# A change to a kernel

A Trainium2 kernel in Tile. Each change is traced through the code before it is run; then its result is given, and at the end why.

## The inputs

From the reference program:

~~~python
D_MODEL = 1024
BATCH = 1
SEQ = 1024
DEPTH = 1
D_CONV = D_MODEL
CONV_A_WIDTH = 31
D_RNN = 1536
N_RNN_HEADS = 16
RNN_HEAD_DIM = D_RNN // N_RNN_HEADS
CONV_B_WIDTH = 4
LRU_C = 8.0
D_FF = 4 * D_MODEL
EPS = 1e-6
SPLITS = (D_CONV, D_CONV, D_RNN, D_RNN, D_MODEL, D_MODEL)
D_IN = sum(SPLITS)
CHUNK = 64
GROUP_W = 512
N_GROUPS = 3
D_MIX = N_GROUPS * GROUP_W
H_A = 4
DH_A = GROUP_W // H_A
CONV_K = 4
POOL_WINDOWS = (2, 4, 8, 16)
N_POOL = len(POOL_WINDOWS)
DC_B = GROUP_W // N_POOL
H_C = 4
DH_C = GROUP_W // H_C
N_MEM = 256
_SIZES = (2 * GROUP_W, GROUP_W, GROUP_W, GROUP_W, 2 * H_A, GROUP_W, GROUP_W, GROUP_W, GROUP_W)
N_IN = sum(_SIZES)
_OFFS = tuple(int(v) for v in np.cumsum(_SIZES)[:-1])
_drawn_inputs = setup_inputs
def setup_inputs(seed=0):
    out = dict(first_inputs(seed))
    for name, value in second_inputs(seed + 1).items():
        if name != "x":
            out[name + "_2"] = value
    return out
def setup_inputs(seed=0):
    import zlib
    import numpy as np
    out = dict(_drawn_inputs(seed))
    spreads = {}
    factors = {'g_mix': 4.681,
     'conv_a_b': 3.622,
     'ln_g': 16.255,
     'ln_b': 26.858,
     'b_rg_a': 8.0,
     'b_rg_x': 8.0,
     'g_mlp': 3.041,
     'conv_b_2': 40.015,
     'mem_norm_g_2': 8.0,
     'mlstm_norm_g_2': 4.378,
     'pool_scale_2': 4.824}
    for name, (base, spread) in spreads.items():
        noise = np.random.default_rng([zlib.crc32(name.encode()), seed]).standard_normal(out[name].shape)
        drawn = base * np.exp(spread * noise) if base else spread * noise
        out[name] = __import__('jax').numpy.asarray(drawn.astype(out[name].dtype))
    for name, factor in factors.items():
        out[name] = (out[name] * factor).astype(out[name].dtype)
    return out
~~~

## The kernel

This version passes the check below.

~~~python
from contextlib import ExitStack
import numpy as np
import concourse.bass as bass
import concourse.tile as tile
from concourse import mybir
F32 = mybir.dt.float32
F32R = mybir.dt.float32r
AF = mybir.ActivationFunctionType
ALU = mybir.AluOpType
AX = mybir.AxisListType
P = 128
S = 1024
HALF = 512
D = 1024
EPS = 1e-6
KC = D // P
N_RNN = 16
HEAD = 96
N_MEM = 256
SCALE = 128.0 ** -0.5
V_COLS = (
    ("g_mix", 8), ("b_in", 56), ("conv_a_b", 8), ("ln_g", 8), ("ln_b", 8),
    ("conv_b_b", 12), ("b_rg_a", 16), ("b_rg_x", 16), ("lam", 16), ("g_mlp", 8),
    ("norm_g_2", 8), ("conv_b_2", 8), ("mlstm_norm_g_2", 4), ("pool_scale_2", 4),
    ("mem_norm_g_2", 8), ("g_final", 8), ("final_norm_g_2", 8), ("conv_a_w", 8 * 31), ("conv_b_w", 12 * 4), ("conv_w_2", 8 * 4),
    ("gate_b", 1), ("inv_count", 16),
)
V_OFF = {}
_o = 0
for _n, _c in V_COLS:
    V_OFF[_n] = _o
    _o += _c
V_TOTAL = _o
RNN_ORDER = np.concatenate([np.concatenate([np.arange(HEAD) + (4 * g + j) * HEAD, np.arange(32) + (4 * g + 3) * HEAD + 32 * j])
                            for g in range(4) for j in range(3)])
IN_ORDER = np.concatenate([np.arange(2048), 2048 + RNN_ORDER, 3584 + RNN_ORDER, np.arange(5120, 7168)])
class Act:
    def __init__(self, n):
        self.n = n
        self.h = {}
        self.l = {}
    def H(self, hf, k):
        return self.h[hf, k // 2][:, k % 2, :]
    def L(self, hf, k):
        return self.l[hf, k // 2][:, k % 2, :]
class Builder:
    def __init__(self, nc, tc, io, out):
        self.nc, self.tc, self.io, self.out = nc, tc, io, out
        self.n = 0
    def name(self, s):
        self.n += 1
        return f"{s}_{self.n}"
    def page(self, tag, dt=F32, shape=(P, S)):
        return self.pages.tile(list(shape), dt, tag=tag, name=self.name(tag))
    def roll(self, dt=F32, shape=(P, S)):
        return self.rolls.tile(list(shape), dt, tag="roll", name=self.name("roll"))
    def tmp(self, tag, dt=F32, shape=(P, HALF)):
        return self.tmps[tag].tile(list(shape), dt, tag=tag, name=self.name(tag))
    def load(self, src, tag="ld"):
        t = self.tmp(tag)
        self.nc.sync.dma_start(t, src)
        return t
    def small(self, shape=(P, 1), tag="small"):
        return self.smalls.tile(list(shape), F32, tag=tag, name=self.name(tag))
    def psum(self, shape=(P, HALF), tag="pm"):
        return self.psums[tag].tile(list(shape), F32, tag=tag, name=self.name(tag))
    def vec(self, name, i=0, n=1):
        o = V_OFF[name] + i
        return self.pv[:, o:o + n]
    def urgent(self):
        return self.tc.high_priority(offset=URGENT)
    def weight(self, src, cols=1024):
        nc = self.nc
        with self.tc.high_priority(offset=W_AHEAD):
            st = self.wst.tile([P, cols], F32, tag="wst", name=self.name("wst"))
            nc.sync.dma_start(st, src)
            h = self.wh.tile([P, cols], F32R, tag="wh", name=self.name("wh"))
            nc.scalar.activation(h, st, AF.Copy)
            l = self.wl.tile([P, cols], F32R, tag="wl", name=self.name("wl"))
            nc.vector.tensor_tensor(l, st, h.bitcast(F32), ALU.subtract)
        return h, l
    def mm3(self, ps, terms, ordered=False):
        n = len(terms) * 3
        i = 0
        if ordered:
            for aH, aL, bH, bL in terms:
                for a, b in ((aL, bH), (aH, bL), (aH, bH)):
                    self.nc.tensor.matmul(ps, a, b, start=i == 0, stop=i == n - 1)
                    i += 1
            return
        for aH, aL, bH, bL in terms:
            for a, b in ((aL, bH), (aH, bL)):
                self.nc.tensor.matmul(ps, a, b, start=i == 0, stop=i == n - 1)
                i += 1
        for aH, aL, bH, bL in terms:
            self.nc.tensor.matmul(ps, aH, bH, start=i == 0, stop=i == n - 1)
            i += 1
    def split(self, srcap, H, L):
        self.nc.scalar.activation(H, srcap, AF.Copy)
        self.nc.vector.tensor_tensor(L, srcap, H.bitcast(F32), ALU.subtract)
    def ct(self, w, act, hf, ordered=False):
        h, l = w
        ps = self.psum()
        self.mm3(ps, [(h[:, k * P:(k + 1) * P], l[:, k * P:(k + 1) * P], act.H(hf, k), act.L(hf, k))
                      for k in range(KC)], ordered)
        return ps
    def act_pages(self, act, hf, pr, tag):
        act.h[hf, pr] = self.page(f"{tag}h{hf}{pr}", F32R, (P, 2, HALF))
        act.l[hf, pr] = self.page(f"{tag}l{hf}{pr}", F32R, (P, 2, HALF))
    def ext_pages(self, act, hf, pr, e):
        act.h[hf, pr] = self.page(f"e{e}", F32R, (P, 2, HALF))
        act.l[hf, pr] = self.page(f"e{e + 2}", F32R, (P, 2, HALF))
    def square_sum(self, acc, x, scale=1.0, eng=None):
        nc = self.nc
        sq = self.tmp("row" if acc is None else "c", shape=(P, x.shape[-1]))
        nc.scalar.activation(sq, x, AF.Square, scale=scale)
        if acc is None:
            return sq
        (eng or nc.vector).tensor_tensor(acc, acc, sq, ALU.add)
        return acc
    def spread(self, acc, const):
        n = acc.shape[-1]
        h, l = self.tmp("c", F32R, (P, n)), self.tmp("c", F32R, (P, n))
        self.split(acc, h, l)
        ps = self.psum((P, n), "pa")
        self.nc.tensor.matmul(ps, const, l, start=True, stop=False)
        self.nc.tensor.matmul(ps, const, h, start=False, stop=True)
        return ps
    def rsqrt(self, v, eps, tag="c", out=None):
        nc, V = self.nc, self.nc.vector
        n = v.shape[-1]
        y, t = self.tmp(tag, shape=(P, n)), self.tmp(tag, shape=(P, n))
        if eps:
            nc.scalar.activation(y, v, AF.Ln, bias=self.epsc if eps == EPS else self.eps2c)
        else:
            nc.scalar.activation(y, v, AF.Ln)
        nc.scalar.activation(y, y, AF.Exp, scale=-0.5)
        if eps:
            V.scalar_tensor_tensor(t, v, eps, y, ALU.add, ALU.mult)
        else:
            V.tensor_tensor(t, v, y, ALU.mult)
        V.scalar_tensor_tensor(t, t, -0.5, y, ALU.mult, ALU.mult)
        out = y if out is None else out
        V.scalar_tensor_tensor(out, t, 1.5, y, ALU.add, ALU.mult)
        return out
    def scaled(self, act, hf, xs, g, rs, tag="act"):
        for k in range(KC):
            if k % 2 == 0:
                self.act_pages(act, hf, k // 2, tag)
            t = self.tmp("c")
            self.nc.vector.scalar_tensor_tensor(t, xs[k], g[:, k:k + 1], rs, ALU.mult, ALU.mult)
            self.split(t, act.H(hf, k), act.L(hf, k))
    def setup(self):
        nc = self.nc
        c = self.consts
        self.pv = c.tile([P, V_TOTAL], F32, name="pv")
        nc.sync.dma_start(self.pv, self.io["pv"])
        self.ident = c.tile([P, P], F32, name="ident")
        nc.gpsimd.memset(self.ident, 0.0)
        nc.gpsimd.affine_select(self.ident, self.ident, pattern=[[-1, P]], compare_op=ALU.not_equal, fill=1.0,
                                base=0, channel_multiplier=1)
        self.epsc = c.tile([P, 1], F32, name="epsc")
        nc.gpsimd.memset(self.epsc, EPS)
        self.eps2c = c.tile([P, 1], F32, name="eps2c")
        nc.gpsimd.memset(self.eps2c, EPS * EPS)
        ones = self.tmp("c", shape=(P, P))
        nc.gpsimd.memset(ones, 1.0)
        for n, f in (("mean_d", 1.0 / D), ("mean_h", 1.0 / P), ("ones_r", 1.0)):
            t = c.tile([P, P], F32R, name=n)
            nc.scalar.activation(t, ones, AF.Copy, scale=f)
            setattr(self, n, t)
        self.gg = c.tile([P, KC], F32, name="gg")
        nc.vector.tensor_tensor(self.gg, self.vec("g_final", 0, KC), self.vec("norm_g_2", 0, KC), ALU.mult)
    def softplus_lam(self):
        nc, V = self.nc, self.nc.vector
        lam = self.vec("lam", 0, N_RNN)
        c = self.consts
        def t(n):
            return c.tile([P, N_RNN], F32, name=n)
        ab, y, w, w2, acc, rec = t("sp_ab"), t("sp_y"), t("sp_w"), t("sp_w2"), t("sp_acc"), t("sp_rec")
        nc.scalar.activation(ab, lam, AF.Abs)
        nc.scalar.activation(y, ab, AF.Exp, scale=-1.0)
        V.tensor_scalar(rec, y, 2.0, None, ALU.add)
        V.reciprocal(rec, rec)
        V.tensor_tensor(w, y, rec, ALU.mult)
        V.tensor_tensor(w2, w, w, ALU.mult)
        V.tensor_scalar(acc, w2, 1.0 / 19.0, 1.0 / 17.0, ALU.mult, ALU.add)
        for k in range(7, 0, -1):
            V.tensor_tensor(acc, acc, w2, ALU.mult)
            V.tensor_scalar(acc, acc, 1.0 / (2 * k + 1), None, ALU.add)
        V.tensor_tensor(acc, acc, w2, ALU.mult)
        V.tensor_scalar(acc, acc, 1.0, None, ALU.add)
        V.tensor_tensor(acc, acc, w, ALU.mult)
        V.tensor_scalar(ab, lam, -1.0, 0.0, ALU.mult, ALU.max)
        V.scalar_tensor_tensor(acc, acc, 2.0, ab, ALU.mult, ALU.add)
        self.sp8 = t("sp8")
        V.tensor_scalar(self.sp8, acc, 8.0, None, ALU.mult)
        self.nsp8 = t("nsp8")
        V.tensor_scalar(self.nsp8, acc, -8.0, None, ALU.mult)
    def norm1(self):
        nc, V = self.nc, self.nc.vector
        self.h = Act(KC)
        self.raw = Act(KC)
        x = [self.page(f"x{k}") for k in range(KC)]
        g = self.vec("g_mix", 0, KC)
        self.a_first = {}
        rs = []
        for hf in range(2):
            sl = slice(hf * HALF, (hf + 1) * HALF)
            acc = None
            for k in range(KC):
                xk = x[k][:, sl]
                nc.sync.dma_start(xk, self.io["x"][k][:, sl])
                if k % 2 == 0:
                    th, tl = (f"e{k // 2}", f"e{4 + k // 2}") if hf == 0 else (f"acth1{k // 2}", f"actl1{k // 2}")
                    self.raw.h[hf, k // 2] = self.page(th, F32R, (P, 2, HALF))
                    self.raw.l[hf, k // 2] = self.page(tl, F32R, (P, 2, HALF))
                H, L = self.raw.H(hf, k), self.raw.L(hf, k)
                nc.scalar.activation(H, xk, AF.Copy, scale=g[:, k:k + 1])
                V.scalar_tensor_tensor(L, xk, g[:, k:k + 1], H.bitcast(F32), ALU.mult, ALU.subtract)
                acc = self.square_sum(acc, xk)
            t = self.tmp("row")
            self.rsqrt(self.spread(acc, self.mean_d), EPS, out=t)
            rs.append(t)
            self.branch_a_raw(hf, rs[hf])
            if hf == 0:
                self.scaled(self.h, 0, [t[:, sl] for t in x], g, rs[0])
        self.scaled(self.h, 1, [t[:, sl] for t in x], g, rs[1])
    def branch_a_raw(self, hf, rs):
        nc, V = self.nc, self.nc.vector
        sl = slice(hf * HALF, (hf + 1) * HALF)
        for c in range(2):
            if hf == 0:
                wv = self.weight(self.io["w_in"][c])
                wg = self.weight(self.io["w_in"][8 + c])
                self.a_first[c] = (wv, wg, self.roll())
            wv, wg, u = self.a_first[c]
            psg = self.ct(wg, self.raw, hf, c == 0 and hf == 0)
            sg = self.tmp("b")
            V.tensor_tensor(sg, psg, rs, ALU.mult)
            nc.scalar.activation(sg, sg, AF.Sigmoid, bias=self.vec("b_in", 8 + c))
            psv = self.ct(wv, self.raw, hf, c == 0 and hf == 0)
            t = self.tmp("b")
            V.tensor_tensor(t, psv, rs, ALU.mult)
            V.scalar_tensor_tensor(u[:, sl], t, self.vec("b_in", c), sg, ALU.add, ALU.mult)
    def branch_a_pair(self, c0):
        nc = self.nc
        us = [self.page(f"e{4 + c}") if c < 4 else self.roll() for c in (c0, c0 + 1)]
        ws = [(self.weight(self.io["w_in"][c]), self.weight(self.io["w_in"][8 + c])) for c in (c0, c0 + 1)]
        for hf in range(2):
            sl = slice(hf * HALF, (hf + 1) * HALF)
            for c, u, (wv, wg) in zip((c0, c0 + 1), us, ws):
                psg = self.ct(wg, self.h, hf)
                sg = self.tmp("b")
                nc.scalar.activation(sg, psg, AF.Sigmoid, bias=self.vec("b_in", 8 + c))
                psv = self.ct(wv, self.h, hf)
                nc.vector.scalar_tensor_tensor(u[:, sl], psv, self.vec("b_in", c), sg, ALU.add, ALU.mult)
        for c, u in zip((c0, c0 + 1), us):
            self.uc[c] = self.page(f"e{c}")
            self.conv_a(c, u, self.uc[c])
    def conv_a(self, c, u, uc):
        V = self.nc.vector
        def w(s):
            return self.vec("conv_a_w", c * 31 + 30 - s)
        step = CONV_STEP
        for s in range(31):
            with self.tc.high_priority(offset=-step * s):
                if s == 0:
                    self.nc.scalar.activation(uc, u, AF.Identity, scale=w(0), bias=self.vec("conv_a_b", c))
                else:
                    V.scalar_tensor_tensor(uc[:, s:], u[:, :S - s], w(s), uc[:, s:], ALU.mult, ALU.add)
    def branch_b_in(self, c, j, v_d):
        nc, V = self.nc, self.nc.vector
        w = self.weight(self.io["w_in"][16 + c])
        xb = self.page("x6")
        for hf in range(2):
            ps = self.ct(w, self.h, hf)
            nc.scalar.activation(xb[:, hf * HALF:(hf + 1) * HALF], ps, AF.Identity, bias=self.vec("b_in", 16 + c))
        v = self.page("x7")
        def wt(s):
            return self.vec("conv_b_w", c * 4 + 3 - s)
        nc.scalar.activation(v, xb, AF.Identity, scale=wt(0), bias=self.vec("conv_b_b", c))
        for s in range(1, 4):
            V.scalar_tensor_tensor(v[:, s:], xb[:, :S - s], wt(s), v[:, s:], ALU.mult, ALU.add)
        for hf in range(2):
            nc.sync.dma_start(v_d[hf][32 * j:32 * j + 32, :], v[HEAD:P, hf * HALF:(hf + 1) * HALF])
        vh = self.page(f"x{j}", F32R)
        vl = self.page(f"x{3 + j}", F32R)
        self.split(v, vh, vl)
        return vh, vl
    def branch_b(self, g, filler):
        nc, V, A, G = self.nc, self.nc.vector, self.nc.scalar, self.nc.gpsimd
        hv = (slice(0, HALF), slice(HALF, S))
        rows = slice(0, HEAD)
        v_d = [self.tmp("ld") for _ in range(2)]
        vs = [self.branch_b_in(3 * g + j, j, v_d) for j in range(3)]
        filler()
        w = self.weight(self.io["w_rg"][g])
        extra = []
        for hf in range(2):
            h, l = self.tmp("row", F32R), self.tmp("row", F32R)
            self.split(v_d[hf][rows, :], h[rows, :], l[rows, :])
            extra.append((h, l))
        gl_d = [self.tmp("c") for _ in range(2)]
        for n in range(4):
            hd = 4 * g + n
            src = [(vs[n][0][rows, sl], vs[n][1][rows, sl]) if n < 3 else (extra[hf][0][rows, :], extra[hf][1][rows, :])
                   for hf, sl in enumerate(hv)]
            gate, a, m, gl = [], [], [], []
            for hf in range(2):
                for i, bname in ((0, "b_rg_a"), (1, "b_rg_x")):
                    ps = self.psum(tag="pa")
                    o = slice((2 * n + i) * P, (2 * n + i + 1) * P)
                    self.mm3(ps, [(w[0][rows, o], w[1][rows, o], *src[hf])])
                    t = self.tmp("a")
                    A.activation(t[rows, :], ps[rows, :], AF.Sigmoid, bias=self.vec(bname, hd)[rows, :])
                    gate.append(t)
            for hf in range(2):
                t = self.tmp("a")
                A.activation(t[rows, :], gate[2 * hf][rows, :], AF.Exp, scale=self.nsp8[rows, hd:hd + 1])
                a.append(t)
            for hf in range(2):
                r = gate[2 * hf][rows, :]
                A.activation(r, r, AF.Tanh, scale=self.sp8[rows, hd:hd + 1])
            for hf in range(2):
                t = self.tmp("c")
                A.activation(t[rows, :], a[hf][rows, :], AF.Square)
                V.scalar_tensor_tensor(gate[2 * hf][rows, :], t[rows, :], 1.0, gate[2 * hf][rows, :], ALU.add, ALU.mult)
                m.append(gate[2 * hf])
            for hf in range(2):
                A.activation(m[hf][rows, :], m[hf][rows, :], AF.Sqrt)
            V.memset(m[0][rows, 0:1], 1.0)
            if n < 3:
                c = 3 * g + n
                wgb = self.weight(self.io["w_in"][28 + c])
                for hf in range(2):
                    psb = self.ct(wgb, self.h, hf)
                    t = self.tmp("b")
                    b = self.vec("b_in", 28 + c)
                    with self.urgent():
                        A.activation(t[rows, :], psb[rows, :], AF.Gelu_apprx_tanh, bias=b[rows, :])
                        A.activation(gl_d[hf][32 * n:32 * n + 32, :], psb[HEAD:P, :], AF.Gelu_apprx_tanh, bias=b[HEAD:P, :])
                    gl.append(t)
            else:
                gl = gl_d
            prev = None
            for hf in range(2):
                r, i_, gt = (self.tmp('c')[rows, :] if n < 3 else None), gate[2 * hf + 1][rows, :], gl[hf][rows, :]
                if n < 3:
                    G.tensor_tensor(r, src[hf][0].bitcast(F32), src[hf][1].bitcast(F32), ALU.add)
                else:
                    r = v_d[hf][rows, :]
                G.tensor_tensor(i_, i_, r, ALU.mult)
                V.tensor_tensor(i_, i_, m[hf][rows, :], ALU.mult)
                V.tensor_tensor_scan(i_, a[hf][rows, :], i_, 0.0 if prev is None else prev[:, HALF - 1:HALF], ALU.mult, ALU.add)
                prev = i_
                G.tensor_tensor(gt, gt, i_, ALU.mult)
                if n < 3:
                    nc.sync.dma_start(self.p_dram[3 * g + n][hf][0:HEAD, :], gt)
                else:
                    for j in range(3):
                        nc.sync.dma_start(self.p_dram[3 * g + j][hf][HEAD:P, :], gl[hf][32 * j:32 * j + 32, :])
    def sig_chunk(self, c, hfs=(0, 1), w=None):
        nc = self.nc
        w = w or self.weight(self.io["w_in"][40 + c])
        for hf in hfs:
            ps = self.ct(w, self.h, hf)
            t = self.tmp("b")
            nc.scalar.activation(t, ps, AF.Sigmoid, bias=self.vec("b_in", 40 + c))
            nc.sync.dma_start(self.sig_dram[c][hf], t)
        return w
    def ln_stats(self, hf):
        nc, V, A = self.nc, self.nc.vector, self.nc.scalar
        sl = slice(hf * HALF, (hf + 1) * HALF)
        acc = self.tmp("row")
        V.tensor_tensor(acc, self.uc[0][:, sl], self.uc[1][:, sl], ALU.add)
        for c in range(2, 8):
            V.tensor_tensor(acc, acc, self.uc[c][:, sl], ALU.add)
        pm = self.spread(acc, self.mean_d)
        acc = None
        for c in range(8):
            x = self.uc[c][:, sl]
            V.tensor_tensor(x, x, pm, ALU.subtract)
            acc = self.square_sum(acc, x)
        rstd = self.rsqrt(self.spread(acc, self.mean_d), EPS)
        for c in range(8):
            x = self.uc[c][:, sl]
            V.tensor_tensor(x, x, rstd, ALU.mult)
            A.activation(x, x, AF.Silu, scale=self.vec("ln_g", c), bias=self.vec("ln_b", c))
    def ln_apply(self, hf):
        sl = slice(hf * HALF, (hf + 1) * HALF)
        for c in range(8):
            if c % 2 == 0:
                self.act_pages(self.u, hf, c // 2, "act")
            self.split(self.uc[c][:, sl], self.u.H(hf, c), self.u.L(hf, c))
    def mixer_in(self):
        self.uc = {}
        n_s = (0, 2, 4, 8, 12)
        for r in range(4):
            if r == 0:
                for c in range(2):
                    self.uc[c] = self.page(f"e{c}")
                    self.conv_a(c, self.a_first[c][2], self.uc[c])
            if r < 3:
                self.branch_a_pair(2 * r + 2)
            sig = list(range(n_s[r], n_s[r + 1]))
            self.branch_b(r, lambda: [self.sig_chunk(c) for c in sig[:2]])
            for c in sig[2:]:
                self.sig_chunk(c)
        self.u = Act(KC)
        for hf in range(2):
            self.ln_stats(hf)
        ws = [self.sig_chunk(12 + i, (0,)) for i in range(4)]
        self.ln_apply(0)
        for i in range(4):
            self.sig_chunk(12 + i, (1,), ws[i])
        self.ln_apply(1)
    def load_split(self, act, hf, srcs, first, tag, ld="ld"):
        for i, src in enumerate(srcs):
            k = first + i
            if k % 2 == 0:
                if k < 8:
                    self.act_pages(act, hf, k // 2, tag)
                else:
                    self.ext_pages(act, hf, k // 2, hf * 4 + k // 2 - 4)
            t = self.load(src, ld)
            self.split(t, act.H(hf, k), act.L(hf, k))
    def mixer_out(self):
        nc, V, A = self.nc, self.nc.vector, self.nc.scalar
        m1 = [None] * 8
        ws = {}
        def ya(c, hf):
            if c not in ws:
                ws[c] = self.weight(self.io["w_a_out"][c])
            if m1[c] is None:
                m1[c] = self.page(f"x{c}")
            sg = self.load(self.sig_dram[c][hf])
            ps = self.ct(ws[c], self.u, hf)
            V.tensor_tensor(m1[c][:, hf * HALF:(hf + 1) * HALF], ps, sg, ALU.mult)
        for b in range(2):
            for hf in range(2):
                for c in range(4 * b, 4 * b + 4):
                    ya(c, hf)
        p = Act(12)
        mx = Act(8)
        for hf in range(2):
            self.load_p(p, hf)
        for pr in range(4):
            w0 = self.weight(self.io["w_b_out"][3 * pr])
            w1 = self.weight(self.io["w_b_out"][3 * pr + 1])
            w2 = self.weight(self.io["w_b_out"][3 * pr + 2])
            for hf in range(2):
                for j, w in ((0, w0), (1, w1)):
                    c = 2 * pr + j
                    sg = self.load(self.sig_dram[8 + c][hf])
                    ps = self.psum()
                    terms = [(w[0][:, k * P:(k + 1) * P], w[1][:, k * P:(k + 1) * P], p.H(hf, k), p.L(hf, k))
                             for k in range(8)]
                    o = j * 512
                    terms += [(w2[0][:, o + k * P:o + (k + 1) * P], w2[1][:, o + k * P:o + (k + 1) * P],
                               p.H(hf, 8 + k), p.L(hf, 8 + k)) for k in range(4)]
                    self.mm3(ps, terms)
                    t = self.tmp("b")
                    V.tensor_tensor(t, ps, sg, ALU.mult)
                    ms = m1[c][:, hf * HALF:(hf + 1) * HALF]
                    V.tensor_tensor(ms, ms, t, ALU.add)
        for hf in range(2):
            for c in range(8):
                if c % 2 == 0:
                    self.act_pages(mx, hf, c // 2, "act")
                self.split(m1[c][:, hf * HALF:(hf + 1) * HALF], mx.H(hf, c), mx.L(hf, c))
        return mx
    def load_p(self, p, hf):
        self.load_split(p, hf, [self.p_dram[c][hf] for c in range(12)], 0, "act", "a")
    def out_proj(self, mx):
        nc, V = self.nc, self.nc.vector
        self.x1 = [None] * 8
        h2 = Act(KC)
        acc = [None, None]
        for b in range(2):
            ws = [self.weight(self.io["w_o"][4 * b + i]) for i in range(4)]
            for hf in range(2):
                sl = slice(hf * HALF, (hf + 1) * HALF)
                for i in range(4):
                    c = 4 * b + i
                    if hf == 0:
                        self.x1[c] = self.page(f"x{c}")
                    xr = self.load(self.io["x"][c][:, sl])
                    ps = self.ct(ws[i], mx, hf)
                    V.tensor_tensor(self.x1[c][:, sl], ps, xr, ALU.add)
                    acc[hf] = self.square_sum(acc[hf], self.x1[c][:, sl])
                if b == 1:
                    rs = self.rsqrt(self.spread(acc[hf], self.mean_d), EPS)
                    self.scaled(h2, hf, [t[:, sl] for t in self.x1], self.vec("g_mlp", 0, KC), rs)
        return h2
    def ct4(self, w, j, act, hf, first=0, cols=slice(0, HALF)):
        ps = self.psum((P, cols.stop - cols.start))
        h, l = w
        self.mm3(ps, [(h[:, j * HALF + k * P:j * HALF + (k + 1) * P], l[:, j * HALF + k * P:j * HALF + (k + 1) * P],
                       act.H(hf, first + k)[:, cols], act.L(hf, first + k)[:, cols]) for k in range(4)])
        return ps
    def mlp(self, h2):
        nc, V, A = self.nc, self.nc.vector, self.nc.scalar
        h3 = Act(KC)
        for e in range(8):
            if e == 6:
                self.mem = self.mem_norm()
            f = Act(4)
            ws = [self.weight(self.io["w_1"][4 * e + i]) for i in range(4)]
            for hf in range(2):
                for pr in range(2):
                    self.ext_pages(f, hf, pr, hf * 4 + pr)
                for i in range(4):
                    ps = self.ct(ws[i], h2, hf, e == 0 and i == 0)
                    t = self.tmp("b")
                    with self.urgent():
                        A.activation(t, ps, AF.Relu)
                    t2 = self.tmp("b")
                    V.tensor_tensor(t2, t, t, ALU.mult)
                    self.split(t2, f.H(hf, i), f.L(hf, i))
            w2 = [self.weight(self.io["w_2"][4 * e + i]) for i in range(4)]
            for hf in range(2):
                sl = slice(hf * HALF, (hf + 1) * HALF)
                acc1 = acc2 = None
                for c in range(8):
                    ps = self.ct4(w2[c // 2], c % 2, f, hf)
                    x = self.x1[c][:, sl]
                    with self.urgent():
                        V.tensor_tensor(x, ps, x, ALU.add)
                    if e == 7:
                        acc1 = self.square_sum(acc1, x)
                        acc2 = self.square_sum(acc2, x, self.vec("g_final", c), nc.gpsimd)
                if e == 7:
                    V.scalar_tensor_tensor(acc2, acc1, EPS, acc2, ALU.mult, ALU.add)
                    rs = self.rsqrt(self.spread(acc2, self.mean_d), EPS * EPS)
                    self.scaled(h3, hf, [t[:, sl] for t in self.x1], self.gg, rs)
                    rs1 = self.rsqrt(self.spread(acc1, self.mean_d), EPS, out=acc1)
                    with self.tc.high_priority(offset=-LATE):
                        for c in range(8):
                            x = self.x1[c][:, sl]
                            V.scalar_tensor_tensor(x, x, self.vec("g_final", c), rs1, ALU.mult, ALU.mult)
                            nc.sync.dma_start(self.x_dram[c][hf], x)
        return h3
    def gates(self, h3):
        nc, V, A, G = self.nc, self.nc.vector, self.nc.scalar, self.nc.gpsimd
        w = self.weight(self.io["w_in_2"][32])
        gb = V_OFF["gate_b"]
        self.acol = self.consts.tile([P, 8, 4], F32, name="acol")
        last = None
        for hf in range(2):
            sl = slice(hf * HALF, (hf + 1) * HALF)
            ig, lf, y, u, z = [self.tmp("a", shape=(4, HALF)) for _ in range(5)]
            ps = self.ct(w, h3, hf)
            V.tensor_scalar(ig, ps[0:4, :], self.pv[0:4, gb:gb + 1], None, ALU.add)
            V.tensor_scalar(lf, ps[32:36, :], self.pv[32:36, gb:gb + 1], None, ALU.add)
            A.activation(y, lf, AF.Abs)
            A.activation(y, y, AF.Exp, scale=-1.0)
            V.tensor_scalar(u, y, 1.0, None, ALU.add)
            A.activation(z, u, AF.Ln)
            V.scalar_tensor_tensor(y, u, -1.0, y, ALU.add, ALU.subtract)
            A.activation(u, z, AF.Exp, scale=-1.0)
            V.tensor_tensor(u, u, y, ALU.mult)
            V.tensor_tensor(z, z, u, ALU.subtract)
            V.scalar_tensor_tensor(lf, lf, 0.0, z, ALU.min, ALU.subtract)
            V.tensor_tensor_scan(u, lf, lf, last[:, 0:1] if hf else 0.0, ALU.add, ALU.bypass)
            V.tensor_tensor(ig, ig, u, ALU.subtract)
            V.tensor_tensor_scan(y, ig, ig, last[:, 1:2] if hf else 0.0, ALU.max, ALU.max)
            if hf == 0:
                last = self.consts.tile([4, 2], F32, name="scan_last")
                V.tensor_copy(last[:, 0:1], u[:, HALF - 1:HALF])
                V.tensor_copy(last[:, 1:2], y[:, HALF - 1:HALF])
            nc.sync.dma_start(self.rows_dram[0][hf], y)
            V.tensor_tensor(u, u, y, ALU.add)
            A.activation(u, u, AF.Exp, scale=-1.0)
            nc.sync.dma_start(self.rows_dram[1][hf], u)
            pt = self.psum((P, 4, 4), "pa")
            for j in range(4):
                nc.tensor.transpose(pt[:, j, :], ig[:, j * P:(j + 1) * P], self.ident[:4, :4])
            V.tensor_copy(self.acol[:, hf * 4:hf * 4 + 4, :], pt)
    def qk_proj(self, h, h3, tags):
        nc, V, A = self.nc, self.nc.vector, self.nc.scalar
        qk = []
        for i, c in enumerate((h, 4 + h)):
            w = self.weight(self.io["w_in_2"][c])
            raw = self.page(tags[2 * i + 1])
            for hf in range(2):
                ps = self.ct(w, h3, hf)
                A.activation(raw[:, hf * HALF:(hf + 1) * HALF], ps, AF.Copy)
            cv = self.roll()
            def wt(s):
                return self.vec("conv_w_2", c * 4 + 3 - s)
            V.tensor_scalar(cv, raw, wt(0), self.vec("conv_b_2", c), ALU.mult, ALU.add)
            for s in range(1, 4):
                V.scalar_tensor_tensor(cv[:, s:], raw[:, :S - s], wt(s), cv[:, s:], ALU.mult, ALU.add)
            A.activation(cv, cv, AF.Silu)
            H = self.page(tags[2 * i], F32R)
            L = self.page(tags[2 * i + 1], F32R)
            self.split(cv, H, L)
            qk += [H, L]
        return qk
    def v_proj(self, hp, h3, tags):
        nc, V, A = self.nc, self.nc.vector, self.nc.scalar
        ws = [self.weight(self.io["w_v_2"][2 * hp + g]) for g in range(2)]
        vh = [self.page(t, F32R, (P, 4, 256)) for t in tags[:2]]
        vl = [self.page(t, F32R, (P, 4, 256)) for t in tags[2:]]
        for t2 in range(4):
            hf = t2 // 2
            ps = self.psum((P, 2, 256))
            for j in range(2):
                sl = slice((t2 % 2 * 2 + j) * P, (t2 % 2 * 2 + j + 1) * P)
                self.mm3(ps[:, j, :], [(h3.H(hf, k)[:, sl], h3.L(hf, k)[:, sl],
                                        ws[k // 4][0][:, (k % 4) * 256:(k % 4 + 1) * 256],
                                        ws[k // 4][1][:, (k % 4) * 256:(k % 4 + 1) * 256]) for k in range(KC)])
            o = slice(t2 % 2 * 2, t2 % 2 * 2 + 2)
            self.split(ps, vh[hf][:, o, :], vl[hf][:, o, :])
        def get(h, j):
            o = slice((h % 2) * P, (h % 2 + 1) * P)
            return vh[j // 4][:, j % 4, o], vl[j // 4][:, j % 4, o]
        return get
    def oz_proj(self, h, h3):
        A, V = self.nc.scalar, self.nc.vector
        wo = self.weight(self.io["w_in_2"][8 + h])
        wz = self.weight(self.io["w_in_2"][12 + h])
        r = []
        for hf in range(2):
            so = self.tmp("b")
            A.activation(so, self.ct(wo, h3, hf), AF.Sigmoid)
            sz = self.tmp("b")
            A.activation(sz, self.ct(wz, h3, hf), AF.Silu)
            r.append((so, sz))
        return r
    def mlstm_attn(self, h, qk, v, oz):
        nc, V, A, G = self.nc, self.nc.vector, self.nc.scalar, self.nc.gpsimd
        qH, qL, kH, kL = qk
        M = nc.tensor.matmul
        for hf in range(2):
            sl = slice(hf * HALF, (hf + 1) * HALF)
            so, sz = oz[hf]
            mb = self.tmp("row")
            nc.sync.dma_start(mb, self.rows_dram[0][hf][h:h + 1, :].partition_broadcast(P))
            num = self.psum(tag="pa")
            acc = None
            nt = 4 * hf + 4
            for j in range(nt):
                d0 = max(0, j * P - hf * HALF)
                n0 = min(d0, 256)
                tr = slice(hf * HALF + n0, (hf + 1) * HALF)
                ss = slice(j * P, (j + 1) * P)
                s = self.psum(tag="pa")
                self.mm3(s[:, n0:], [(kH[:, ss], kL[:, ss], qH[:, tr], qL[:, tr])])
                e = self.tmp("a")
                V.tensor_scalar(e[:, n0:], mb[:, n0:], self.acol[:, j, h:h + 1], 0.0, ALU.subtract, ALU.max)
                A.activation(e[:, n0:], e[:, n0:], AF.Exp, scale=-1.0)
                if j >= 4 * hf:
                    w = d0 + P - n0
                    G.affine_select(e[:, n0:n0 + w], e[:, n0:n0 + w], pattern=[[1, w]], compare_op=ALU.is_ge,
                                    fill=0.0, base=n0 - d0, channel_multiplier=-1)
                V.scalar_tensor_tensor(e[:, n0:], s[:, n0:], SCALE, e[:, n0:], ALU.mult, ALU.mult)
                pH = self.tmp("a", F32R)
                pL = self.tmp("a", F32R)
                self.split(e[:, n0:], pH[:, n0:], pL[:, n0:])
                if acc is None:
                    acc = e
                else:
                    G.tensor_tensor(acc[:, n0:], acc[:, n0:], e[:, n0:], ALU.add)
                vH, vL = v(h, j)
                M(num[:, n0:], vL, pH[:, n0:], start=j == 0, stop=False)
                M(num[:, n0:], vH, pL[:, n0:], start=False, stop=False)
                M(num[:, n0:], vH, pH[:, n0:], start=False, stop=j == nt - 1)
            em = self.tmp("row")
            nc.sync.dma_start(em, self.rows_dram[1][hf][h:h + 1, :].partition_broadcast(P))
            dd = em
            da = self.tmp("c")
            A.activation(da, self.spread(acc, self.ones_r), AF.Abs)
            V.tensor_tensor(dd, da, em, ALU.max)
            V.tensor_tensor(so, so, num, ALU.mult)
            pm = self.spread(self.square_sum(None, so), self.mean_h)
            V.scalar_tensor_tensor(dd, dd, EPS, dd, ALU.mult, ALU.mult)
            V.scalar_tensor_tensor(dd, dd, 1e38, pm, ALU.min, ALU.add)
            rs = self.rsqrt(dd, 0.0)
            V.scalar_tensor_tensor(so, so, self.vec("mlstm_norm_g_2", h), rs, ALU.mult, ALU.mult)
            V.tensor_tensor(so, so, sz, ALU.mult)
            nc.sync.dma_start(self.y_dram[h][hf], so)
    def pool_group(self, gi, h3, tags):
        nc, V, A = self.nc, self.nc.vector, self.nc.scalar
        win = 2 << gi
        w = self.weight(self.io["w_in_2"][16 + gi])
        wz = self.weight(self.io["w_in_2"][20 + gi])
        st = self.tmp("ld", shape=(P, P))
        nc.sync.dma_start(st, self.io["pool_w_2"][gi])
        wp = self.tmp("c", F32R, (P, 2, P))
        self.split(st, wp[:, 0, :], wp[:, 1, :])
        u = self.page(tags[0])
        for hf in range(2):
            ps = self.ct(w, h3, hf)
            A.activation(u[:, hf * HALF:(hf + 1) * HALF], ps, AF.Copy)
        bufs = [self.page(tags[1]), self.page(tags[2])]
        src = u
        for i in range(gi + 1):
            d = 1 << i
            dst = bufs[i % 2]
            V.tensor_copy(dst[:, :d], src[:, :d])
            V.tensor_tensor(dst[:, d:], src[:, d:], src[:, :S - d], ALU.add)
            src = dst
        pl = src
        V.tensor_tensor(pl[:, :win], src[:, :win], self.vec("inv_count", 0, win), ALU.mult)
        V.tensor_tensor(pl[:, :win], pl[:, :win], u[:, :win], ALU.subtract)
        V.scalar_tensor_tensor(pl[:, win:], src[:, win:], 1.0 / win, u[:, win:], ALU.mult, ALU.subtract)
        for hf in range(2):
            sl = slice(hf * HALF, (hf + 1) * HALF)
            pH = self.tmp("c", F32R)
            pL = self.tmp("c", F32R)
            self.split(pl[:, sl], pH, pL)
            psz = self.ct(wz, h3, hf)
            sz = self.tmp("b")
            A.activation(sz, psz, AF.Silu)
            ps = self.psum(tag="pa")
            self.mm3(ps, [(wp[:, 0, :], wp[:, 1, :], pH, pL)])
            V.scalar_tensor_tensor(sz, ps, self.vec("pool_scale_2", gi), sz, ALU.mult, ALU.mult)
            nc.sync.dma_start(self.y_dram[4 + gi][hf], sz)
    def mem_norm(self):
        nc, V = self.nc, self.nc.vector
        raw = []
        acc = None
        for i in range(4):
            r = self.tmp("c", shape=(P, 2, N_MEM))
            nc.sync.dma_start(r, self.io["mem_2"][i])
            raw.append(r)
            for j in range(2):
                acc = self.square_sum2(acc, r[:, j, :])
        rs = self.rsqrt(self.spread2(acc, self.mean_d), EPS, "a")
        mH = [self.roll(F32R, (P, 4, N_MEM)) for _ in range(2)]
        mL = [self.tmp("a", F32R, (P, 2, N_MEM)) for _ in range(4)]
        for k in range(KC):
            r = raw[k // 2][:, k % 2, :]
            V.scalar_tensor_tensor(r, r, self.vec("mem_norm_g_2", k), rs, ALU.mult, ALU.mult)
            self.split(r, mH[k // 4][:, k % 4, :], mL[k // 2][:, k % 2, :])
        return (lambda k: mH[k // 4][:, k % 4, :]), (lambda k: mL[k // 2][:, k % 2, :])
    def square_sum2(self, acc, x):
        sq = self.tmp("row" if acc is None else "a", shape=(P, N_MEM))
        self.nc.scalar.activation(sq, x, AF.Square)
        if acc is None:
            return sq
        self.nc.vector.tensor_tensor(acc, acc, sq, ALU.add)
        return acc
    def spread2(self, acc, const):
        h, l = self.tmp("a", F32R, (P, N_MEM)), self.tmp("a", F32R, (P, N_MEM))
        self.split(acc, h, l)
        ps = self.psum((P, N_MEM), "pa")
        self.nc.tensor.matmul(ps, const, l, start=True, stop=False)
        self.nc.tensor.matmul(ps, const, h, start=False, stop=True)
        return ps
    def mem_kv(self, mH, mL, kv_tags):
        km = [self.page(t, F32R, (P, 4, N_MEM)) for t in kv_tags[:2]]
        vm = [self.page(t, F32R, (P, 2, HALF)) for t in kv_tags[2:]]
        for h in range(4):
            w = self.weight(self.io["w_kv_k"][h])
            ps = self.psum((P, N_MEM))
            self.mm3(ps, [(w[0][:, k * P:(k + 1) * P], w[1][:, k * P:(k + 1) * P], mH(k), mL(k)) for k in range(KC)])
            self.split(ps, km[0][:, h, :], km[1][:, h, :])
        wv = [self.weight(self.io["w_kv_v"][g]) for g in range(4)]
        for t in range(2):
            ps = self.psum()
            sl = slice(t * P, (t + 1) * P)
            self.mm3(ps, [(mH(k)[:, sl], mL(k)[:, sl],
                           wv[k // 2][0][:, (k % 2) * HALF:(k % 2 + 1) * HALF],
                           wv[k // 2][1][:, (k % 2) * HALF:(k % 2 + 1) * HALF]) for k in range(KC)])
            self.split(ps, vm[0][:, t, :], vm[1][:, t, :])
        self.km, self.vm = km, vm
    def attn_proj(self, h, h3, tags):
        A, V = self.nc.scalar, self.nc.vector
        w = self.weight(self.io["w_in_2"][24 + h])
        wz = self.weight(self.io["w_in_2"][28 + h])
        qH, qL = self.page(tags[0], F32R), self.page(tags[1], F32R)
        sz = []
        for hf in range(2):
            sl = slice(hf * HALF, (hf + 1) * HALF)
            self.split(self.ct(w, h3, hf), qH[:, sl], qL[:, sl])
            z = self.tmp("b")
            A.activation(z, self.ct(wz, h3, hf), AF.Silu)
            sz.append(z)
        return qH, qL, sz
    def attn_head(self, h, pr):
        nc, V, A = self.nc, self.nc.vector, self.nc.scalar
        qH, qL, sz = pr
        for hf in range(2):
            pt = [self.psum(tag="pa") for _ in range(2)]
            for j2 in range(2):
                s = self.psum((P, 2, N_MEM), "pa")
                for j in range(2):
                    o = hf * HALF + (j2 * 2 + j) * P
                    sl = slice(o, o + P)
                    self.mm3(s[:, j, :], [(qH[:, sl], qL[:, sl], self.km[0][:, h, :], self.km[1][:, h, :])])
                mx = self.small((P, 2), "small2")
                V.tensor_reduce(mx, s, AX.X, ALU.max)
                V.tensor_scalar(mx, mx, -SCALE, None, ALU.mult)
                e = self.tmp("a", shape=(P, 2, N_MEM))
                sm = self.small((P, 2), "small2")
                for j in range(2):
                    A.activation(e[:, j, :], s[:, j, :], AF.Exp, bias=mx[:, j:j + 1], scale=SCALE, accum_out=sm[:, j:j + 1])
                V.reciprocal(sm, sm)
                for j in range(2):
                    V.tensor_scalar(e[:, j, :], e[:, j, :], sm[:, j:j + 1], None, ALU.mult)
                    for m in range(2):
                        o = (j2 * 2 + j) * P
                        nc.tensor.transpose(pt[m][:, o:o + P], e[:, j, m * P:(m + 1) * P], self.ident)
            terms = []
            for m in range(2):
                pH, pL = self.tmp("a", F32R), self.tmp("a", F32R)
                self.split(pt[m], pH, pL)
                hs = slice(h * P, (h + 1) * P)
                terms.append((self.vm[0][:, m, hs], self.vm[1][:, m, hs], pH, pL))
            ps = self.psum(tag="pa")
            self.mm3(ps, terms)
            V.tensor_tensor(sz[hf], ps, sz[hf], ALU.mult)
            nc.sync.dma_start(self.y_dram[8 + h][hf], sz[hf])
    def block2(self, h3, mem):
        E = [f"e{i}" for i in range(8)]
        X = [f"x{i}" for i in range(8)]
        cp, qk, v, oz = {}, {}, {}, {}
        for step in BLOCK2:
            kind, i = step[:-1], int(step[-1])
            if kind == "kv":
                self.mem_kv(*mem, E[0:4])
            elif kind == "gates":
                self.gates(h3)
            elif kind == "proj":
                cp[i] = self.attn_proj(i, h3, E[4 + i % 2 * 2:6 + i % 2 * 2])
            elif kind == "mem":
                self.attn_head(i, cp.pop(i))
            elif kind == "v":
                v[i] = self.v_proj(i, h3, (X[4:8], E[0:4])[i])
            elif kind == "qk":
                qk[i] = self.qk_proj(i, h3, (X[0:4], E[4:8])[i % 2])
            elif kind == "oz":
                oz[i] = self.oz_proj(i, h3)
            elif kind == "lstm":
                self.mlstm_attn(i, qk.pop(i), v[i // 2], oz.pop(i))
            else:
                self.pool_group(i, h3, [X[j] for j in POOL_PAGES[i]])
    def final(self):
        nc, V, G, A = self.nc, self.nc.vector, self.nc.gpsimd, self.nc.scalar
        x = [None] * 8
        ya = [Act(8), Act(8)]
        order = (2, 1, 0)
        for i, grp in enumerate(order):
            a, first = ya[i // 2], i % 2 * 4
            for hf in range(2):
                self.load_split(a, hf, [self.y_dram[4 * grp + c][hf] for c in range(4)], first, "act")
        for i, grp in enumerate(order):
            a, first = ya[i // 2], i % 2 * 4
            ws = [self.weight(self.io["w_out_2"][grp * 4 + j]) for j in range(4)]
            pieces = ((0, 0, HALF), (1, 0, HALF)) if i < 2 else ((0, 0, HALF), (1, 0, 256), (1, 256, HALF))
            prev = None
            for hf, c0, c1 in pieces:
                sl = slice(hf * HALF + c0, hf * HALF + c1)
                acc = None
                for c in range(8):
                    if i == 0:
                        if hf == 0:
                            x[c] = self.page(f"x{c}")
                        nc.sync.dma_start(x[c][:, sl], self.x_dram[c][hf])
                    ps = self.ct4(ws[c // 2], c % 2, a, hf, first, slice(c0, c1))
                    xs = x[c][:, sl]
                    V.tensor_tensor(xs, ps, xs, ALU.add)
                    if i == 2:
                        acc = self.square_sum(acc, xs)
                        if prev and c >= SHIFT:
                            self.finish(x, c - SHIFT, *prev)
                if i == 2:
                    if prev:
                        for c in range(8 - SHIFT, 8):
                            self.finish(x, c, *prev)
                    last = hf == 1 and c1 == HALF
                    for c in range(8 - N_POOL_END if last else 8, 8):
                        A.activation(x[c][:, sl], x[c][:, sl], AF.Copy, scale=self.vec("final_norm_g_2", c))
                    rs = self.tmp("row", shape=(P, c1 - c0))
                    self.rsqrt(self.spread(acc, self.mean_d), EPS, out=rs)
                    prev = (sl, rs, last)
        for c in range(8):
            self.finish(x, c, *prev)
    def finish(self, x, c, sl, rs, last):
        nc = self.nc
        xs = x[c][:, sl]
        if last and c >= 8 - N_POOL_END:
            nc.gpsimd.tensor_tensor(xs, xs, rs, ALU.mult)
        else:
            nc.vector.scalar_tensor_tensor(xs, xs, self.vec("final_norm_g_2", c), rs, ALU.mult, ALU.mult)
        nc.sync.dma_start(self.out[c][:, sl], xs)
    def build(self):
        tc = self.tc
        MT = bass.MemoryType
        with (
            tc.tile_pool(name="consts", bufs=1) as self.consts,
            tc.tile_pool(name="smalls", bufs=8) as self.smalls,
            tc.tile_pool(name="wst", bufs=2) as self.wst,
            tc.tile_pool(name="wh", bufs=N_W) as self.wh,
            tc.tile_pool(name="wl", bufs=N_W) as self.wl,
            tc.tile_pool(name="pages", bufs=1) as self.pages,
            tc.tile_pool(name="rolls", bufs=N_ROLL) as self.rolls,
            ExitStack() as stack,
            tc.tile_pool(name="dram", bufs=1, space=MT.DRAM) as dram,
        ):
            self.tmps = {t: stack.enter_context(tc.tile_pool(name="tmp_" + t, bufs=n)) for t, n in N_TMP.items()}
            self.psums = {t: stack.enter_context(tc.tile_pool(name=t, bufs=n, space=MT.PSUM)) for t, n in N_PS.items()}
            def dt(n, i, shape):
                return dram.tile(list(shape), F32, tag=f"{n}{i}", name=f"{n}{i}")
            self.p_dram = [[dt("p", 2 * c + hf, (P, HALF)) for hf in range(2)] for c in range(12)]
            self.sig_dram = [[dt("sig", 2 * c + hf, (P, HALF)) for hf in range(2)] for c in range(16)]
            self.y_dram = [[dt("y", 2 * c + hf, (P, HALF)) for hf in range(2)] for c in range(12)]
            self.x_dram = [[dt("xd", 2 * c + hf, (P, HALF)) for hf in range(2)] for c in range(8)]
            self.rows_dram = [[dt("rows", 2 * i + hf, (4, HALF)) for hf in range(2)] for i in range(2)]
            self.setup()
            self.norm1()
            self.softplus_lam()
            self.mixer_in()
            mx = self.mixer_out()
            h2 = self.out_proj(mx)
            h3 = self.mlp(h2)
            self.block2(h3, self.mem)
            self.final()
W_AHEAD = 200
LATE = 400
URGENT = 300
CONV_STEP = 30
N_ROLL = 2
N_TMP = {"a": 6, "b": 4, "c": 5, "ld": 2, "row": 3}
N_PS = {"pm": 4, "pa": 4}
N_W = 4
BLOCK2 = ("kv0", "proj0", "proj1", "gates0", "mem0", "v0", "proj2", "mem1", "qk0", "proj3", "mem2", "oz0", "mem3",
          "lstm0", "qk1", "oz1", "lstm1", "v1", "qk2", "oz2", "lstm2", "qk3", "pool0", "pool1", "pool2", "pool3", "oz3", "lstm3")
POOL_PAGES = ((4, 5, 6), (6, 7, 4), (4, 5, 6), (0, 1, 2))
N_POOL_END = 3
SHIFT = 2
def _ct(w):
    k, c = w.shape
    return w.reshape(k // P, P, c // P, P).transpose(2, 1, 0, 3).reshape(c // P, P, k)
def _tc(w):
    k, c = w.shape
    return w.reshape(k // 256, 2, P, c // HALF, HALF).transpose(3, 0, 2, 1, 4).reshape(-1, P, 1024)
def _ct_groups(w):
    k, c = w.shape
    return w.reshape(k // HALF, 4, P, c // 256, 2, P).transpose(0, 3, 2, 4, 1, 5).reshape(-1, P, 1024)
def _layout(a):
    o = {}
    o["x"] = a["x"].reshape(S, D).T.reshape(KC, P, S)
    o["w_in"] = _ct(a["w_in"][0][:, IN_ORDER])
    o["w_a_out"] = _ct(a["w_a_out"][0])
    wb = a["w_b_out"][0][RNN_ORDER].reshape(12, P, 4, 2, P)
    units = []
    for pr in range(4):
        for j in range(2):
            units.append(wb[:8, :, pr, j, :].transpose(1, 0, 2).reshape(P, 1024))
        units.append(wb[8:, :, pr, :, :].transpose(1, 2, 0, 3).reshape(P, 1024))
    o["w_b_out"] = np.stack(units)
    wr = np.zeros((4, P, 4, 2, P), np.float32)
    for i, n in enumerate(("w_rg_a", "w_rg_x")):
        wr[:, :HEAD, :, i, :HEAD] = a[n][0].reshape(4, 4, HEAD, HEAD).transpose(0, 2, 1, 3)
    o["w_rg"] = wr.reshape(4, P, 1024)
    o["w_o"] = _ct(a["w_o"][0])
    o["w_1"] = _ct(a["w_1"][0])
    o["w_2"] = _ct_groups(a["w_2"][0])
    w2 = a["w_in_2"][0]
    gates = np.zeros((D, P), np.float32)
    gates[:, 0:4] = w2[:, 2560:2564]
    gates[:, 32:36] = w2[:, 2564:2568]
    o["w_in_2"] = _ct(np.concatenate([w2[:, :1024], w2[:, 1536:2560], w2[:, 2568:], gates], axis=1))
    o["w_v_2"] = w2[:, 1024:1536].reshape(2, 4, P, 2, 256).transpose(3, 0, 2, 1, 4).reshape(4, P, 1024)
    o["mem_2"] = a["mem_2"].reshape(N_MEM, 4, 2, P).transpose(1, 3, 2, 0)
    o["w_kv_k"] = _ct(a["w_mem_kv_2"][0][:, :HALF])
    o["w_kv_v"] = _tc(a["w_mem_kv_2"][0][:, HALF:])
    o["pool_w_2"] = a["pool_w_2"][0]
    o["w_out_2"] = _ct_groups(a["w_out_2"][0])
    pv = np.zeros((P, V_TOTAL), np.float32)
    for n, c in V_COLS:
        off = V_OFF[n]
        if n == "gate_b":
            pv[0:4, off] = a["b_gates_2"][0, :4]
            pv[32:36, off] = a["b_gates_2"][0, 4:]
        elif n == "inv_count":
            pv[:, off:off + c] = (np.float32(1.0) / np.arange(1, c + 1, dtype=np.float32))[None, :]
        elif n in ("conv_a_w", "conv_b_w", "conv_w_2"):
            w = a[n][0][:, RNN_ORDER] if n == "conv_b_w" else a[n][0]
            kw, ch = w.shape
            pv[:, off:off + c] = w.reshape(kw, ch // P, P).transpose(2, 1, 0).reshape(P, c)
        elif n in ("b_rg_a", "b_rg_x", "lam"):
            pv[:HEAD, off:off + c] = a[n].reshape(c, HEAD).T
        else:
            v = a[n].reshape(-1)
            v = v[IN_ORDER] if n == "b_in" else v[RNN_ORDER] if n == "conv_b_b" else v
            pv[:, off:off + c] = v.reshape(c, P).T
    o["pv"] = pv
    return {k: np.ascontiguousarray(v) for k, v in o.items()}
def trace(nc, arrays):
    io = {n: nc.dram_tensor(f"in_{n}", v.shape, F32, kind="ExternalInput").ap() for n, v in arrays.items()}
    out = nc.dram_tensor("out_0_dram", (KC, P, S), F32, kind="ExternalOutput").ap()
    with tile.TileContext(nc) as tc:
        Builder(nc, tc, io, out).build()
def kernel(**inputs):
    import concourse.bacc as bacc
    from concourse.bass_utils import run_bass_kernel_spmd
    nc = bacc.Bacc("TRN2", target_bir_lowering=False, num_devices=1, dynamic_dma_scratch_size=1024)
    arrays = _layout({n: np.asarray(v) for n, v in inputs.items()})
    trace(nc, arrays)
    r = run_bass_kernel_spmd(nc, [{f"in_{n}": v for n, v in arrays.items()}], core_ids=[0])
    return np.ascontiguousarray(np.asarray(r.results[0]["out_0_dram"]).reshape(D, S).T).reshape(1, S, D)
~~~

## The check

Each version is built for the chip and then run in the instruction-level simulator with its race detector on. The run must end, and the outputs must be finite and agree with the reference within bounds. A version can fail by a data race, a semaphore race, a deadlock, NaN or inf, wrong values, a read of memory that it has not written, or a refusal by the build. The simulator fills memory that was never written with NaN and refuses most reads of bytes that still belong to an earlier tile. Tile gives a tile its slot at its first write; tiles of one tag take their slots in the order in which the code first writes them, while other ready work may be reordered; a deadlock over slots is found when the kernel is built.

## Change 1, to the kernel above

~~~diff
--- before.py
+++ after.py
@@ -928,7 +928,7 @@
 N_PS = {"pm": 4, "pa": 4}
 N_W = 4
 BLOCK2 = ("kv0", "proj0", "proj1", "gates0", "mem0", "v0", "proj2", "mem1", "qk0", "proj3", "mem2", "oz0", "mem3",
-          "lstm0", "qk1", "oz1", "lstm1", "v1", "qk2", "oz2", "lstm2", "qk3", "pool0", "pool1", "pool2", "pool3", "oz3", "lstm3")
+          "lstm0", "qk1", "oz1", "lstm1", "v1", "qk2", "oz2", "lstm2", "qk3", "pool0", "pool1", "oz3", "pool2", "pool3", "lstm3")
 POOL_PAGES = ((4, 5, 6), (6, 7, 4), (4, 5, 6), (0, 1, 2))
 N_POOL_END = 3
 SHIFT = 2
~~~

### Trace

1. One hunk. In `BLOCK2` the step "oz3" moves from after "pool3" to between "pool1" and "pool2". No instruction is added or removed and no shape changes. It touches the order of first writes and the lifetimes in tag "b" (`N_TMP` "b": 4), in the weight tags "wst" (2), "wh" and "wl" (`N_W = 4`), and in PSUM tag "pm" (4).

2. What `oz_proj(3)` holds. Per `hf` it runs `so = self.tmp("b")` with `A.activation(so, self.ct(wo, h3, hf), AF.Sigmoid)`, then `sz = self.tmp("b")` with `A.activation(sz, self.ct(wz, h3, hf), AF.Silu)`. Two trips give four tiles: so0, sz0, so1, sz1. That is 4 of the 4 slots of "b".

3. When they are released. Their only readers are in `mlstm_attn`: `so, sz = oz[hf]`, `V.tensor_tensor(so, so, num, ALU.mult)`, `V.tensor_tensor(so, so, sz, ALU.mult)` and the DMA to `self.y_dram[h][hf]`. A slot comes free only after the "lstm3" work for that half, which needs `qk.pop(3)`, `v[1]` and slots in "row", "a", "c", "pa". In the old order "lstm3" follows "oz3" directly, with no "b" tile between them; `mlstm_attn` itself takes none.

4. The new order places pool2 and pool3 between. Each runs, per `hf`, `sz = self.tmp("b")` then `A.activation(sz, psz, AF.Silu)`. First writes of "b" in code order: pool1 sz (two), so0, sz0, so1, sz1, pool2 sz hf0, pool2 sz hf1, pool3 sz hf0, pool3 sz hf1. Pool2's first sz is the fifth live tile and needs a release that only lstm3 gives. Can lstm3 hf 0 run ahead of pool2, given that ready work may be reordered?

5. Inputs of lstm3. "qk3" stands before the pools and uses `E[4:8]` since 3 % 2 = 1; `v[1]` uses `E[0:4]`. The pools use `X` pages (4,5,6) and (0,1,2). No page is shared, so pages do not block it. `rows_dram` and `acol` come from "gates0". The data are ready.

6. Tag "row" and "a". `pool_group` takes no tile of either, so `mb`, `e`, `pH`, `pL` of lstm3 have no pool tile before them in order. These two tags leave lstm3 free.

7. Tag "pa". In pool2 hf 0: `ps = self.psum(tag="pa")`, first written by `self.mm3(ps, ...)`, read by `V.scalar_tensor_tensor(sz, ps, self.vec("pool_scale_2", gi), sz, ...)`. That read needs `sz`, which has no slot. First-write order in "pa": pool2 hf0, pool2 hf1, pool3 hf0, pool3 hf1, then lstm3's `s` (trip j = 0) and `num`. At best the four pool tiles are all written; they fill the 4 slots, and each waits for its `sz`. Lstm3's first `s = self.psum(tag="pa")` is fifth in order and finds no slot. If fewer pool tiles are written, `s` is still behind them in order. Either way `num` is never produced.

8. Tag "c", as a second test. Pool2 takes `wp`, then `pH`, `pL` per half; pool3 the same. These are read by `mm3` into "pa", so they can drain as far as "pa" allows, and lstm3's `da = self.tmp("c")` comes after them. This tag does not by itself add to the cycle, and it offers no way out of the one in step 7.

9. Tag "pm" and weights. `psz = self.ct(wz, h3, hf)` is read only by the blocked Silu. Order after oz3: pool2 `ps` hf0, hf1 (released by the Copy into `u`), `psz` hf0, hf1 (held), pool3 `ps` twice (released), `psz` twice (held): four held of 4, which just fits. Weights wo, wz of oz3 are released after their matmuls, and pool `w`, `wz` likewise; no weight tile waits on lstm3. Nothing here breaks earlier or frees a "b" slot.

10. Is any earlier release of "b" possible? Pool1's two sz tiles end with their DMA to `y_dram[5]`, and oz3's tiles take those slots. For pool2's sz to be written, all four oz3 tiles must be written first, by tag order, and all four stay live. sz0 is last read after `rs`, which depends on `so * num`; so0 likewise. Every release passes through `num`.

11. The cycle: pool2's `sz` waits for a "b" slot; the slot waits on `V.tensor_tensor(so, so, num, ALU.mult)`; `num` waits on `s`, which waits for a "pa" slot behind four pool tiles; those wait on their `sz`. It holds on every schedule. Values would be unchanged were it to run, as only order moves, and no space grows. The forecast is a deadlock over slots, found when the kernel is built.

Verdict before the run: it deadlocks (chance of passing: 3 in 100).

### Result

The version deadlocked.

~~~text
DeadlockException: Deadlock detected!
Tile b_2500_16045 (needed by I-16046, InstActivation from kernel.py::716) is waiting for a slot of tag 'b' of pool 'tmp_b' (bufs=4); all of that tag's slots are held by b_2476_15827, b_2478_15854, b_2480_15881, b_2482_15908.
Tile pa_2532_16250 (needed by I-16251, InstMatmult from kernel.py::93) is waiting for a slot of tag 'pa' of pool 'pa' (bufs=4); all of that tag's slots are held by pa_2501_16047, pa_2506_16084, pa_2524_16204, pa_2529_16241.
Tile pm_2665_16665 (needed by I-16666, InstMatmult from kernel.py::93) is waiting for a slot of tag 'pm' of pool 'pm' (bufs=4); all of that tag's slots are held by pm_2499_16020, pm_2504_16057, pm_2522_16177, pm_2527_16214.
Tile wh_2689_16913 (needed by I-16914, InstActivation from kernel.py::78) is waiting for a slot of tag 'wh' of pool 'wh' (bufs=4); all of that tag's slots are held by wh_2653_16641, wh_2656_16647, wh_2659_16653, wh_2662_16659.
Tile wst_2694_16923 (needed by I-16924, InstDMACopy from kernel.py::76) is waiting for a slot of tag 'wst' of pool 'wst' (bufs=2); all of that tag's slots are held by wst_2688_16911, wst_2691_16917.
If the tiles on a line above must be live at the same time, raise bufs= for their tag or give some of them another tag.
  line 1004, in kernel: trace(nc, arrays)
  line 997, in trace: with tile.TileContext(nc) as tc:
~~~

## Trying a fix

Steps 7, 10 and 11 found it: b_2500 is pool2's `sz`, b_2476 to b_2482 are oz3's four tiles, and pa_2532 is lstm3's `s` behind four pool tiles. Pool `sz` needs slots lstm3 does not release; "ld" supplies them without growing SBUF.

~~~diff
--- before.py
+++ after.py
@@ -713,5 +713,5 @@
             self.split(pl[:, sl], pH, pL)
             psz = self.ct(wz, h3, hf)
-            sz = self.tmp("b")
+            sz = self.tmp("ld")
             A.activation(sz, psz, AF.Silu)
             ps = self.psum(tag="pa")
~~~

No "b" tile is now first written between oz3 and lstm3. Each pool `sz` leaves its "ld" slot after its own product and store, so the "pa" and "pm" tiles drain. Tag "ld" has 2 slots for `st` and `sz`, and lstm3 takes none; the loads in `final` come later. Shapes and space are unchanged. The main risk is an unseen ordering among "ld" and "c", but every wait there points to earlier code. Chance of passing: 94 in 100.

The patched version passed the check.

The run confirms that the oz3 move passes once the pools' `sz` leaves "b"; the patched version was not run on a chip. The patch cures the fault for the check and keeps the new order. It gives up slots: all four pools' `sz` now share two "ld" slots with `st`. Pool0 and pool1 did not need the new tag, so a tag chosen per group is another place, untested.

## Why change 1 failed

By the check's description, a tile gets its slot at its first write, and tiles of one tag are first written in code order; the message shows tiles waiting for held slots. Work placed between a producer and its consumer therefore deadlocks when it needs a slot that only the consumer frees and also keeps from the consumer a slot that the consumer needs first. Here pool2's `sz` waits for a "b" slot that only lstm3 frees, and the four pool tiles in "pa" keep lstm3's `s` from a slot. Before the change, nothing between `oz_proj` and `mlstm_attn` took a "b" tile, and the pools' `sz` tiles drained to `y_dram` first.

On a chip. The build stops while the instructions are being ordered, so no program exists and nothing reaches a chip.

The trace in hindsight. Steps 4 and 7 decided it. Step 3 is false in "Their only readers are" followed by three lines: `self.square_sum(None, so)` and `V.scalar_tensor_tensor(so, so, self.vec("mlstm_norm_g_2", h), rs, ...)` also read `so`; both come after `num`, so the cycle stands. The result settles step 7's open branch, as all four pool 'pa' tiles were written, and confirms step 9's four held 'pm' tiles. Step 9's "no weight tile waits on lstm3" holds for the weights of oz3 and the pools; the 'wh' and 'wst' lines show the weights of `final` waiting behind the same cycle. The failing version never ran, so it does not test step 11's claim of unchanged values; the patched version, with the same step order, agrees with the reference within the bounds.

To carry over. When a reordering puts other steps between a producer and its consumer, count the tiles the producer holds per tag against `bufs`. If an inserted step needs one more tile of a full tag, check whether it also keeps from the consumer a slot that the consumer needs first, in that tag or another, by holding it or by standing before the consumer in the order of first writes. If it does not, and the consumer is otherwise ready without that step (its data among the rest), the consumer can still run ahead and free the slots.
